# A change to a kernel

A Trainium2 kernel in raw Bass. Each change is traced through the code before it is run; then its result is given, and at the end why.

## The inputs

From the reference program:

~~~python
D_MODEL = 1024
BATCH = 1
SEQ = 512
DEPTH = 2
HEAD_DIM = 64
BLOCK = 128
EPS = 1e-6
NEG = -1e30
A_HEADS = 4
A_QK_DIM = 2 * HEAD_DIM
A_V_DIM = 2 * HEAD_DIM
B_HEADS = 8
B_KV_HEADS = 2
B_HALF_WINDOW = 128
C_PATTERNS = ((128, 1), (512, 4), (2048, 16))
C_HEADS_PER_GROUP = 4
C_HEADS = C_HEADS_PER_GROUP * len(C_PATTERNS)
D_HEADS = 12
D_Q_LORA = 384
D_KV_LORA = 256
D_NOPE = 64
D_ROPE = 32
D_V = 64
ROPE_THETA = 10000.0
NUM_BUCKETS = 32
MAX_DISTANCE = 1024
N_BIAS_HEADS = A_HEADS + B_HEADS
D_FF = -(-8 * D_MODEL // (3 * 256)) * 256
AB_IN = A_HEADS * (2 * A_QK_DIM + A_V_DIM) + (B_HEADS + 2 * B_KV_HEADS) * HEAD_DIM
AB_OUT = A_HEADS * A_V_DIM + B_HEADS * HEAD_DIM
CD_IN = 3 * C_HEADS * HEAD_DIM + D_Q_LORA + D_KV_LORA + D_ROPE
CD_OUT = C_HEADS_PER_GROUP * HEAD_DIM + D_HEADS * D_V
kernel_name = 'hybrid_diff_swa_dilated_mla_encoder'
_drawn_inputs = setup_inputs
def setup_inputs(seed: int = 0) -> dict:
    key = jax.random.key(seed)
    ks = jax.random.split(key, 24)
    f = jnp.float32
    ne = (DEPTH + 1) // 2
    no = DEPTH // 2
    def w(k, shape, fan_in):
        return jax.random.normal(k, shape, f) * fan_in ** -0.5
    def gain(k, shape):
        return 1.0 + 0.05 * jax.random.normal(k, shape, f)
    return {
        'x': jax.random.normal(ks[0], (BATCH, SEQ, D_MODEL), f),
        'bias_table': 0.3 * jax.random.normal(ks[1], (NUM_BUCKETS, N_BIAS_HEADS), f),
        'attn_norm': gain(ks[2], (DEPTH, D_MODEL)),
        'ffn_norm': gain(ks[3], (DEPTH, D_MODEL)),
        'final_norm': gain(ks[4], (D_MODEL,)),
        'ab_w_in': w(ks[5], (ne, D_MODEL, AB_IN), D_MODEL),
        'ab_lambda_q1': 0.1 * jax.random.normal(ks[6], (ne, HEAD_DIM), f),
        'ab_lambda_k1': 0.1 * jax.random.normal(ks[7], (ne, HEAD_DIM), f),
        'ab_lambda_q2': 0.1 * jax.random.normal(ks[8], (ne, HEAD_DIM), f),
        'ab_lambda_k2': 0.1 * jax.random.normal(ks[9], (ne, HEAD_DIM), f),
        'ab_subln': gain(ks[10], (ne, A_V_DIM)),
        'ab_sink': 0.5 * jax.random.normal(ks[11], (ne, B_HEADS), f),
        'ab_w_o': w(ks[12], (ne, AB_OUT, D_MODEL), AB_OUT),
        'cd_w_in': w(ks[13], (no, D_MODEL, CD_IN), D_MODEL),
        'cd_q_norm': gain(ks[14], (no, D_Q_LORA)),
        'cd_w_q_b': w(ks[15], (no, D_Q_LORA, D_HEADS * (D_NOPE + D_ROPE)), D_Q_LORA),
        'cd_kv_norm': gain(ks[16], (no, D_KV_LORA)),
        'cd_w_kv_b': w(ks[17], (no, D_KV_LORA, D_HEADS * (D_NOPE + D_V)), D_KV_LORA),
        'cd_w_o': w(ks[18], (no, CD_OUT, D_MODEL), CD_OUT),
        'ffn_w_gate': w(ks[19], (DEPTH, D_MODEL, D_FF), D_MODEL),
        'ffn_w_up': w(ks[20], (DEPTH, D_MODEL, D_FF), D_MODEL),
        'ffn_w_down': w(ks[21], (DEPTH, D_FF, D_MODEL), D_FF),
    }
def setup_inputs(seed=0):
    import zlib
    import numpy as np
    out = dict(_drawn_inputs(seed))
    spreads = {}
    factors = {'ab_lambda_q1': 3.417,
     'ab_lambda_k2': 8.0,
     'ab_sink': 8.0,
     'cd_q_norm': 8.0,
     'cd_kv_norm': 6.124}
    for name, (base, spread) in spreads.items():
        noise = np.random.default_rng([zlib.crc32(name.encode()), seed]).standard_normal(out[name].shape)
        drawn = base * np.exp(spread * noise) if base else spread * noise
        out[name] = __import__('jax').numpy.asarray(drawn.astype(out[name].dtype))
    for name, factor in factors.items():
        out[name] = (out[name] * factor).astype(out[name].dtype)
    return out
~~~

## The kernel

This version passes the check below. Parts that the changes do not touch are left out, as marked.

~~~python
import math
from contextlib import ExitStack
import numpy as np
import concourse.bass as bass
from concourse import mybir
F32 = mybir.dt.float32
F32R = mybir.dt.float32r
ALU = mybir.AluOpType
ACT = mybir.ActivationFunctionType
AX = mybir.AxisListType
P = 128
T = 512
DM = 1024
KC = DM // P
TB = T // P
D_FF = 2816
FC = D_FF // P
DOWN_HALF = FC // 2
HD = 64
# ... lines 20 to 25 left out
A_HEADS, B_HEADS = 4, 8
D_HEADS, D_NOPE, D_ROPE = 12, 64, 32
# ... lines 28 to 30 left out
A_UNITS = 3 * A_HEADS
U_KB, U_VB, U_QB = A_UNITS, A_UNITS + 1, A_UNITS + 2
N_AB = A_UNITS + 2 + 4
U_WO0 = N_AB
U_GU0 = U_WO0 + KC
U_DN0 = U_GU0 + 2 * FC
U_C = U_DN0 + 2 * KC
# ... lines 38 to 40 left out
U_D = U_LAT + N_LAT
U_WO1 = U_D + D_HEADS
# ... lines 43 to 45 left out
VECS = ((1024, 1, 1 << 20, 0, 4), (512, 1, 128, 4, 8), (384, 1, 64, 0, 4), (256, 4, 64, 4, 4), (256, 4, 127, 8, 4))
# ... lines 47 to 53 left out
def build_program(nc, io):
    with ExitStack() as ctx:
# ... lines 56 to 59 left out
        def sem(name):
            return ctx.enter_context(nc.semaphore(name))
# ... lines 62 to 70 left out
        sc = sb("sc", [P, 4, T])
        pn = sb("pn", [P, 2, T])
        tq = sb("tq", [P, 2, T + P])
        bias = sb("bias", [P, 2, 1024])
        og = sb("og", [P, 3, T])
# ... lines 76 to 87 left out
        row_sum = sb("row_sum", [P, 32])
        inv_sum = sb("inv_sum", [P, 8])
        sink_exp = sb("sink_exp", [P, 8])
# ... lines 91 to 108 left out
        v_ab = region(R0 + 4096, 2, 2, TB, P)
        pt_ab = region(R0 + 6144, 2, 2, TB, T)
        g_bank = [pb("g0"), pb("g1")]
        s_bank = [pb("s0"), pb("s1")]
        t_bank = [pb("t0"), pb("t1")]
        o_bank = pb("o_bank")
# ... lines 115 to 118 left out
        unit_done = sem("unit_done")
# ... lines 120 to 129 left out
        x_added = sem("x_added")
# ... lines 131 to 140 left out
        proj_t = sem("proj_t")
# ... lines 142 to 144 left out
        scored = sem("scored")
        shift_ready = sem("shift_ready")
        exp_done = sem("exp_done")
        recip_done = sem("recip_done")
        part_done = sem("part_done")
        p_ready = sem("p_ready")
# ... lines 151 to 157 stand in the diff
        oc_lo = sem("oc_lo")
        silu_done = sem("silu_done")
        silu_in = sem("silu_in")
        up_scaled = sem("up_scaled")
        h_ready = sem("h_ready")
        h_hi = sem("h_hi")
# ... lines 164 to 192 left out
        def load_unit(sp, u, slot, name=None, first=None, j=None):
            if name is None:
                src, first = unit_source(u)
# ... lines 196 to 203 left out
            sp.dma_start(raw[:, slot, 0:src.shape[2]], at).then_inc(raw_loaded[slot], 16)
        def prep_hi(act, u, slot, tiles, half=None):
            half = u // 2 if half is None else half
            act.wait_ge(raw_loaded[slot], 16 * half + 16)
# ... lines 208 to 210 left out
            act.activation(w_hi[:, slot, 0:n], raw[:, slot, 0:n], ACT.Copy).then_inc(w_hi_done, 1)
# ... lines 212 to 216 left out
        def three(pe, out, l_hi, l_lo, r_hi, r_lo, first, last):
            pe.matmul(out, l_hi, r_hi, start=first, stop=False)
            pe.matmul(out, l_lo, r_hi, start=False, stop=False)
            return pe.matmul(out, l_hi, r_lo, start=False, stop=last)
        def wtile(slot, kc):
            return w_hi[:, slot, kc * P:(kc + 1) * P], w_lo[:, slot, kc * P:(kc + 1) * P]
        def pe_stat(pe, n, acc):
            if n >= 1:
                pe.wait_ge(bc_used, n)
            for b in range(TB):
                mm = pe.matmul(m_bank[:, b:b + 1], acc[:, b * P:(b + 1) * P], ones[:, 0:1], start=True, stop=True)
            mm.then_inc(stat_ready, 1)
        def dve_mean(dve, n, count):
            dve.wait_ge(stat_ready, n + 1)
            dve.tensor_scalar(mean_sq[:, :], m_bank[:, 0:TB], 1.0 / count, EPS, ALU.mult, ALU.add).then_inc(ms_ready, 1)
# ... lines 232 to 234 left out
        def dve_diag(dve, n, diag):
            dve.wait_ge(inv_ready, n + 1)
            dve.tensor_tensor(diag.rearrange("p (b t) -> p b t", b=TB),
                              ident[:, :].unsqueeze(1).broadcast_to([P, TB, P]),
                              inv_rms[:, :].unsqueeze(2).broadcast_to([P, TB, P]), ALU.mult).then_inc(diag_ready, 1)
# ... lines 240 to 242 left out
        def act_chunk(act, k, m, par, gain, with_xg=True, first_two=False):
            act.wait_ge(x_added, 8 * k + m + 1)
# ... lines 245 to 254 left out
            act.activation(tq[:, par, 0:T], chunk(xT, m), ACT.Square).then_inc(sq_done, 1)
# ... lines 256 to 259 left out
        def dve_chunk_lo(dve, k, m, gain):
            dve.wait_ge(xg_hi_done, 8 * k + m + 1)
            g = gains[:, gain + m:gain + m + 1] if isinstance(m, int) else gains[:, bass.ds(m + gain, 1)]
            dve.scalar_tensor_tensor(xg_chunk(1, m), chunk(xT, m), g, xg_chunk(0, m).bitcast(F32),
                                     ALU.mult, ALU.subtract).then_inc(xg_lo_done, 1)
        def pool_acc_start(pool, k):
            if k >= 1:
                pool.wait_ge(stat_ready, NORM_AT[k - 1] + 1)
            if k in (1, 3):
                pool.wait_ge(p_ready, (AB_TILES, ALL_TILES)[k // 2])
            pool.memset(sc[:, 3, :], 0.0).then_inc(acc_added, 1)
        def pool_acc(pool, k, m, par):
            pool.wait_ge(sq_done, 8 * k + m + 1)
            pool.wait_ge(acc_added, 9 * k + m + 1)
            pool.tensor_tensor(sc[:, 3, :], sc[:, 3, :], tq[:, par, 0:T], ALU.add).then_inc(acc_added, 1)
        NORM_AT = [0, 1 + A_HEADS, 2 + A_HEADS, 5 + A_HEADS, 6 + A_HEADS]
        def kind_ab(u):
            return "qkv"[u % 3] if u < A_UNITS else {U_KB: "k", U_VB: "v"}.get(u, "q")
        def qk_index(u):
            return sum(kind_ab(x) != "v" for x in range(u))
        QK_AB = qk_index(N_AB)
        def slot_ab(u):
            return (u // 3) % 2 if u < A_UNITS else (0 if u < U_QB else (u - U_QB) % 2)
        def b_keys(b):
            return max(0, b - 1), min(TB, b + 2)
# ... lines 285 to 290 stand in the diff
        def a_set(h, b):
            return 5 * h + b + 1
        def b_set(n):
            return A_SETS + n + 1
        def sync_program(sp):
            for n in range(4):
# ... lines 297 to 301 left out
            sp.dma_start(vec_dram[:, 0:n_first], sc[0:NH_BIAS, :, :].rearrange("p a t -> p (a t)")[:, 0:n_first]).then_inc(vec_stored, 16)
            sp.dma_start(vec_dram[:, n_first:VEC_LEN], pn[0:NH_BIAS, 0, :]).then_inc(vec_stored, 16)
            sp.wait_ge(vec_stored, 32)
            def store_rows(v):
                length, _, _, first, heads = VECS[v]
# ... lines 307 to 309 left out
            def load_bias(v, head, slot, width, dst=None):
                length, _, _, first, _ = VECS[v]
                src = bass.AP(rep_dram.tensor, REP_AT[v] + (head - first) * P * length + P - 1,
                              [[length - 1, P], [1, width]])
                sp.dma_start(bias[:, slot, 0:width] if dst is None else dst, src).then_inc(bias_loaded[slot], 16)
# ... lines 315 to 323 left out
            for h in range(A_HEADS):
                for u in range(3 * h + 4, 3 * h + 7):
                    load_unit(sp, u, u % 2)
                if h == 0:
                    sp.wait_ge(rows_stored[1], 16)
                sp.wait_ge(scored, 8 * (h + 1))
                if h + 2 < A_HEADS:
                    load_bias(0, h + 2, h % 2, 896)
                else:
                    e = h + 2 - A_HEADS
                    load_bias(1, b_head(e), e % 2, 384)
            u = 3 * A_HEADS + 4
            for e in range(B_HEADS):
                if u < U_WO0 + 2:
                    load_unit(sp, u, u % 2)
                    u += 1
                if e + 2 < B_HEADS:
                    sp.wait_ge(scored, 8 * A_HEADS + 4 * (e + 1))
                    load_bias(1, b_head(e + 2), e % 2, 384)
            for v in (2, 3, 4):
                sp.wait_ge(rows_stored[v], 16)
            for e in range(2):
                sp_bias_c(sp, load_bias, e)
            stream_loop(sp, "w_o0", U_WO0, U_WO0 + 2, U_GU0)
            stream_loop(sp, "w_gu0", U_GU0, U_GU0, U_DN0)
# ... lines 349 to 351 left out
        def stream_loop(sp, name, first, u0, u1):
            assert (u1 - u0) % 2 == 0
            with sp.Fori(0, (u1 - u0) // 2) as i:
                for s in range(2):
                    load_unit(sp, i * 2 + (u0 + s), (u0 + s) % 2, name, first, i * 2 + (u0 - first + s))
# ... lines 357 to 381 left out
        def pool_qk_lo(pool, i, u, dst):
            pool.wait_ge(qk_hi, i + 1)
            pool.tensor_tensor(dst[1], tq[:, u % 2, 0:T], dst[0].bitcast(F32), ALU.subtract).then_inc(qk_lo, 1)
# ... lines 385 to 387 left out
        def pool_evac_ab(pool, u):
            prep_lo(pool, u + 2, u % 2, KC)
            if kind_ab(u) != "v":
                pool_qk_lo(pool, qk_index(u), u, qk_dst(u))
        def pool_oc_lo(pool, c, src, before=0):
            pool.wait_ge(oc_hi, before + c + 1)
            pool.tensor_tensor(oc[:, 1, c, :], src, oc[:, 0, c, :].bitcast(F32), ALU.subtract).then_inc(oc_lo, 1)
        def pool_ab(pool):
            pool_root(pool, 0)
            pool_evac_ab(pool, 0)
            pool_evac_ab(pool, 1)
            pool_evac_ab(pool, 2)
            for h in range(A_HEADS):
                for b in range(TB):
                    if b >= 1:
                        pool_evac_ab(pool, 3 * (h + 1) + b - 1)
                    if h >= 1 and b == 1:
# ... lines 405 to 428 stand in the diff
            pool_acc_start(pool, k)
            with pool.Fori(0, KC // 2) as i:
                for s in range(2):
                    prep_lo(pool, i * 2 + (u0 + s + 2), (u0 + s) % 2, KC)
                    pool_acc(pool, k, i * 2 + s, s)
            pool_root_slot(pool, layer, 0)
        def pool_root_slot(pool, layer, which):
            pool_root(pool, NORM_AT[(1, 3)[layer] + which])
        def pool_ffn(pool, layer):
            u0, u1 = ((U_GU0, U_DN0), (U_GU1, U_DN1))[layer]
            k = (2, 4)[layer]
            f0 = FC * layer
            def hidden_lo(f, par):
                pool.wait_ge(h_hi, f + f0 + 1)
                pool.tensor_tensor(hid_chunk(1, f), pn[:, par, :], hid_chunk(0, f).bitcast(F32),
# ... lines 444 to 473 left out
        def scalar_program(act):
# ... lines 475 to 477 left out
            act.dma_start(og[0:NB + 1, 0, :], io["one_hot"][:, VEC_AT[3]:VEC_LEN]).then_inc(consts_loaded, 16)
            act.dma_start(gains[:, :], io["gains"]).then_inc(consts_loaded, 16)
            act.dma_start(sink[:, :], bass.AP(io["sink"].tensor, 0, [[0, P], [1, B_HEADS]])).then_inc(consts_loaded, 16)
            act.dma_start(og[:, 1, 0:4 * HD], bass.AP(io["lambdas"].tensor, 0, [[0, P], [1, 4 * HD]])).then_inc(consts_loaded, 16)
# ... lines 482 to 493 left out
        def act_evac_ab(act, u):
            prep_hi(act, u + 2, u % 2, KC)
            if kind_ab(u) != "v":
                act.wait_ge(proj_t, u + 1)
                act.activation(qk_dst(u)[0], tq[:, u % 2, 0:T], ACT.Copy).then_inc(qk_hi, 1)
        def act_exp(act, s, bias_col=None):
            act.activation(sc[:, s % 4, :], sc[:, s % 4, :], ACT.Exp, scale=-1.0, bias=neg_max[:, s % 8:s % 8 + 1],
                           accum_out=row_sum[:, s % 8:s % 8 + 1]).then_inc(exp_done, 1)
        def act_set(act, n, dst, src):
            act.wait_ge(t_ready, n + 1)
            act.activation(dst, src, ACT.Copy).then_inc(pt_hi, 1)
        def bank3(bank, blocks, width=P):
            return bank[:, 0:blocks * width].rearrange("p (a t) -> p a t", a=blocks)
        def act_ab(act):
            act_evac_ab(act, 0)
            act_evac_ab(act, 1)
            act_evac_ab(act, 2)
            for h in range(A_HEADS):
                for b in range(TB):
# ... lines 513 to 517 left out
                        act_o_norm(act, h - 1)
                    if b == 0:
                        act_set(act, a_set(h, -1), v_ab[:, h % 2, 0, :, :], bank3(t_bank[a_set(h, -1) % 2], TB))
                    if b >= 1:
                        act_evac_ab(act, 3 * (h + 1) + b - 1)
                    if h >= 2 and b == 0:
                        act.wait_ge(pv_done, h - 1)
# ... lines 525 to 531 stand in the diff
                    ks, ke = b_keys(b)
                    w = (ke - ks) * P
                    head = j + 4 * hd
                    act.wait_ge(shift_ready, n + 1)
                    act.activation(sc[:, s % 4, 0:w], sc[:, s % 4, 0:w], ACT.Exp, scale=-1.0,
                                   bias=neg_max[:, s % 8:s % 8 + 1], accum_out=row_sum[:, s % 8:s % 8 + 1])
                    act.activation(sink_exp[:, s % 8:s % 8 + 1], neg_max[:, s % 8:s % 8 + 1], ACT.Exp,
                                   bias=sink[:, head:head + 1]).then_inc(exp_done, 1)
# ... lines 540 to 560 stand in the diff
            if h >= 1:
                act.wait_ge(oc_lo, h)
            act.activation(og[:, 1, :], o_bank[:, :], ACT.Square)
            act.activation(og[:, 0, :], o_bank[:, :], ACT.Copy).then_inc(o_copied, 1)
        def act_oc_a(act, h):
            act.wait_ge(bc_used, 2 + h)
            act.activation(oc[:, 0, h, :], og[:, 1, :], ACT.Copy).then_inc(oc_hi, 1)
        def act_o_b(act, e):
            act.wait_ge(pv_done, A_HEADS + e + 1)
            if e % 2 == 0:
                act.wait_ge(oc_lo, A_HEADS + e // 2)
            half = e % 2
            act.activation(og[half * HD:(half + 1) * HD, 0, :], o_bank[0:HD, :], ACT.Copy).then_inc(o_copied, 1)
            if half:
                act.wait_ge(o_copied, A_HEADS + e + 1)
                act.activation(oc[:, 0, A_HEADS + e // 2, :], og[:, 0, :], ACT.Copy).then_inc(oc_hi, 1)
        def act_wo(act, layer):
            k = (1, 3)[layer]
            u0 = (U_WO0, U_WO1)[layer]
# ... lines 580 to 592 left out
        def act_ffn(act, layer):
            u0, u1 = ((U_GU0, U_DN0), (U_GU1, U_DN1))[layer]
# ... lines 595 to 597 left out
            def hidden(f, par, u, tiles, half=None):
                prep_hi(act, u, u0 % 2, tiles, half and half[0])
                act.wait_ge(silu_in, f + f0 + 1)
                act.activation(sc[:, par, :], tq[:, 0, 0:T], ACT.Silu).then_inc(silu_done, 1)
# ... lines 602 to 605 left out
                act.activation(hid_chunk(0, f), pn[:, par, :], ACT.Copy).then_inc(h_hi, 1)
# ... lines 607 to 630 left out
        def vector_program(dve):
# ... lines 632 to 649 left out
            for m in range(KC):
                if m % 2 == 0:
                    dve.wait_ge(x_loaded[m // 2], 16)
                dve.sem_inc(x_added, 1)
# ... lines 654 to 663 left out
        def dve_evac_ab(dve, u):
            dve.wait_ge(unit_done, u + 1)
            if u >= 2 and kind_ab(u - 2) != "v":
                dve.wait_ge(qk_lo, qk_index(u - 2) + 1)
            scale = HD ** -0.5 if kind_ab(u) == "q" else 1.0
            dve.scalar_tensor_tensor(tq[:, u % 2, 0:T], g_bank[u % 2][:, :], scale, rstd[:, :],
                                     ALU.mult, ALU.mult).then_inc(proj_t, 1)
        def dve_set(dve, n, dst_lo, src, dst_hi):
            dve.wait_ge(pt_hi, n + 1)
            dve.tensor_tensor(dst_lo, src, dst_hi.bitcast(F32), ALU.subtract).then_inc(t_free, 1)
        def score(dve, s, width, bank, bias_ap):
            dve.wait_ge(s_ready, s + 1)
            dve.tensor_tensor_reduce(out=sc[:, s % 4, 0:width], in0=bank[:, 0:width], in1=bias_ap, scale=-1.0, scalar=BIG,
                                     op0=ALU.add, op1=ALU.min, accum_out=neg_max[:, s % 8:s % 8 + 1]).then_inc(scored, 1)
        def dve_ab(dve):
            for u in range(3):
                dve_evac_ab(dve, u)
            for h in range(A_HEADS):
                dve.wait_ge(bias_loaded[h % 2], 16 * (h // 2 + 1))
                for b in range(TB):
# ... lines 684 to 687 left out
                    dve.wait_ge(exp_done, 2 * n + 2)
                    dve.reciprocal(inv_sum[:, c:c + 2], row_sum[:, c:c + 2]).then_inc(recip_done, 1)
                    dve.wait_ge(recip_done, n + 1)
                    s1 = (2 * n + 1) % 4
                    dve.tensor_scalar(sc[:, s1, :], sc[:, s1, :], inv_sum[:, c + 1:c + 2], lam[:, 4:5], ALU.mult,
                                      ALU.mult).then_inc(part_done, 1)
                    dve.wait_ge(part_done, n + 1)
                    dve.scalar_tensor_tensor(pn[:, n % 2, :], sc[:, s1 - 1, :], inv_sum[:, c:c + 1], sc[:, s1, :],
                                             ALU.mult, ALU.add).then_inc(p_ready, 1)
                    if b == 0:
                        k = a_set(h, -1)
                        dve_set(dve, k, v_ab[:, h % 2, 1, :, :], bank3(t_bank[k % 2], TB), v_ab[:, h % 2, 0, :, :])
                    if b >= 1:
                        dve_evac_ab(dve, 3 * (h + 1) + b - 1)
                    if h >= 1 and b == 1:
                        dve_mean(dve, h, P)
                    if h >= 1 and b == 2:
                        dve_diag(dve, h, og[:, 2, :])
                    if h >= 1 and b == 3:
                        dve_o_norm(dve, h - 1)
# ... lines 708 to 714 stand in the diff
                    ks, ke = b_keys(b)
                    w = (ke - ks) * P
                    head = e // 2 + 4 * (e % 2)
                    c = s % 8
                    if b == 0:
                        dve.wait_ge(bias_loaded[e % 2], 16 * ((A_HEADS + e) // 2 + 1))
                    j0 = (ks - b + 1) * P
                    score(dve, s, w, s_bank[s % 2], bias[:, e % 2, j0:j0 + w])
# ... lines 723 to 735 stand in the diff
                if n == 1:
                    dve_mean(dve, A_HEADS, P)
                if n == 2:
# ... lines 739 to 754 stand in the diff
                                     ALU.mult).then_inc(bc_used, 1)
        def dve_panel(dve, k, m, u_last, bank, gain, with_xg=True):
            dve.wait_ge(unit_done, u_last + 1)
            dve.tensor_tensor(chunk(xT, m), bank[:, :], chunk(xT, m), ALU.add).then_inc(x_added, 1)
            dve.wait_ge(x_added, 8 * k + m + 1)
            if with_xg:
                dve_chunk_lo(dve, k, m, gain)
        def dve_wo(dve, layer):
            k = (1, 3)[layer]
            u0 = (U_WO0, U_WO1)[layer]
            gain = (G_FFN0, G_FFN1)[layer]
            with dve.Fori(0, KC // 2) as i:
                for s in range(2):
                    dve_panel(dve, k, i * 2 + s, i * 2 + (u0 + s), g_bank[s], gain)
# ... lines 769 to 774 left out
        def dve_ffn(dve, layer):
            u0, u1 = ((U_GU0, U_DN0), (U_GU1, U_DN1))[layer]
# ... lines 777 to 780 left out
            def hidden(f, par, u, first=False):
# ... lines 782 to 784 left out
                dve.tensor_tensor(tq[:, 0, 0:T], g_bank[0][:, :], rstd[:, :], ALU.mult).then_inc(silu_in, 1)
# ... lines 786 to 788 left out
                dve.tensor_tensor(tq[:, 1, 0:T], g_bank[1][:, :], rstd[:, :], ALU.mult).then_inc(up_scaled, 1)
# ... lines 790 to 793 left out
                dve.tensor_tensor(pn[:, par, :], sc[:, par, :], tq[:, 1, 0:T], ALU.mult).then_inc(h_ready, 1)
# ... lines 795 to 816 left out
        def unit_step(pe, u, kc, tiles, bank, rhs, slot, free=None, chunks=None):
            if kc == 0:
                pe.wait_ge(w_lo_done, u + 1)
                if free is not None:
                    pe.wait_ge(*free)
            if chunks is not None:
                pe.wait_ge(xg_lo_done, chunks + kc + 1)
            w_h, w_l = wtile(slot, kc)
            mm = three(pe, bank[:, :], w_h, w_l, rhs[0][:, kc, :], rhs[1][:, kc, :], kc == 0, kc == tiles - 1)
            if kc == tiles - 1:
                mm.then_inc(unit_done, 1)
        xg_parts = (xg[:, 0], xg[:, 1])
        oc_parts = (oc[:, 0], oc[:, 1])
        def ab_step(pe, u, kc):
            unit_step(pe, u, kc, KC, g_bank[u % 2], xg_parts, u % 2,
                      free=(proj_t, u - 1) if u >= 2 else None, chunks=0 if u == 0 else None)
        def pe_set(pe, n, src, blocks, identity=None):
            if n >= 2:
                pe.wait_ge(t_free, n - 1)
            bank = t_bank[n % 2]
            for c in range(blocks):
                mm = pe.transpose(bank[:, c * P:(c + 1) * P], src(c), ident[:, :])
            mm.then_inc(t_ready, 1)
        def pe_ab(pe):
# ... lines 841 to 849 left out
            for h in range(A_HEADS):
                pe.wait_ge(qk_lo, 2 * h + 2)
                for b in range(TB):
                    n = 4 * h + b
                    for m in range(2):
# ... lines 855 to 858 left out
                        cols = slice(b * P, (b + 1) * P)
                        q, k = q_ab[rows, h % 2], k_ab[rows, h % 2]
                        three(pe, s_bank[s % 2][:, :], q[:, 0, cols], q[:, 1, cols], k[:, 0, :], k[:, 1, :],
                              True, True).then_inc(s_ready, 1)
                    for step in range(6 * b, 6 * b + 6):
                        ab_step(pe, 3 * (h + 1) + step // KC, step % KC)
                    if b == 0:
                        if h >= 1:
                            pe_pv_a(pe, h - 1)
                        u = 3 * h + 2
                        pe.wait_ge(proj_t, u + 1)
                        pe_set(pe, a_set(h, -1), lambda c: tq[:, u % 2, c * P:(c + 1) * P], TB)
                    if h >= 1 and b == 1:
                        pe.wait_ge(o_copied, h)
                        pe_stat(pe, h, og[:, 1, :])
                    if h >= 1 and b == 2:
# ... lines 875 to 881 stand in the diff
                    s = 8 * A_HEADS + n
                    ks, ke = b_keys(b)
                    if n % 8 == 0:
                        pe.wait_ge(qk_lo, 10 + j)
                    pe.wait_ge(scored, s - 1)
                    rows, cols, keys = slice(hd * HD, (hd + 1) * HD), slice(b * P, (b + 1) * P), slice(ks * P, ke * P)
# ... lines 888 to 912 stand in the diff
                pe.wait_ge(o_copied, h)
            for kc in range(TB):
                mm = three(pe, o_bank[:, :], v_ab[:, h % 2, 0, kc, :], v_ab[:, h % 2, 1, kc, :],
                           pt_ab[:, h % 2, 0, kc, :], pt_ab[:, h % 2, 1, kc, :], kc == 0, kc == TB - 1)
# ... lines 917 to 939 stand in the diff
            k = (1, 3)[layer]
            for s in range(2):
                for kc in range(KC):
                    unit_step(pe, u0 + s, kc, KC, g_bank[s], xg_parts, (u0 + s) % 2,
                              free=(x_added, 8 * k + 7 + s), chunks=8 * k if s == 0 else None)
                if s == 0:
                    pe.wait_ge(acc_added, 9 * (k + 1))
                    pe_stat(pe, n, sc[:, 3, :])
                else:
                    pe_broadcast(pe, n, sc[:, 2, :])
            with pe.Fori(1, FC) as i:
                for s in range(2):
                    for kc in range(KC):
                        unit_step(pe, i * 2 + (u0 + s), kc, KC, g_bank[s], xg_parts, (u0 + s) % 2,
                                  free=((silu_in, up_scaled)[s], i + FC * layer))
            hid_parts = (hid[:, 0], hid[:, 1])
            def down(u, s, par, free, panel0=False):
                slot = (u1 + s) % 2
                pe.wait_ge(w_lo_done, u + 1)
                if s == 0:
                    pe.wait_ge(*free)
                for kc in range(DOWN_HALF):
# ... lines 962 to 965 left out
                    mm = three(pe, g_bank[par][:, :], w_h, w_l, hid_parts[0][:, c, :], hid_parts[1][:, c, :],
                               c == 0, c == FC - 1)
                mm.then_inc(unit_done, 1)
# ... lines 969 to 992 left out
        T_AB = N_AB
# ... lines 994 to 1035 left out
        def sp_bias_c(sp, load_bias, e):
            c, hd = e // 2, e % 2
            p, g = c // 3, c % 3
            head, slot = 4 * g + 2 * p + hd, e % 2
# ... lines 1040 to 1043 left out
            if g == 0:
                length = VECS[2][0]
                src = bass.AP(rep_dram.tensor, REP_AT[2] + head * P * length + P - 1, [[length - 1, P], [0, TB], [1, 2 * P]])
                sp.dma_start(bias[:, slot, :].rearrange("p (b j) -> p b j", b=TB), src).then_inc(bias_loaded[slot], 16)
            else:
                load_bias(2 + g, head, slot, P)
        def sp_layer1(sp, load_bias):
            sp.wait_ge(h_lo, FC)
            sp.dma_start(pn[:, 0, :], io["comb_select"]).then_inc(select_loaded, 16)
# ... lines 1053 to 1069 left out
        def c_step(pe, u, kc):
            j = u - U_C
            free = (proj_t, T_AB + j - 1) if j >= 2 else (x_added, 8 * 2 + 7 + j)
            unit_step(pe, u, kc, KC, g_bank[j % 2], xg_parts, u % 2, free=free, chunks=16 if j == 0 else None)
        def pe_layer1(pe):
# ... lines 1075 to 1083 left out
            for t in range(len(C_TILE_LIST)):
# ... lines 1085 to 1091 left out
                for i, b in enumerate(blocks):
# ... lines 1093 to 1098 left out
                    mm = three(pe, out, *args, True, True)
                mm.then_inc(s_ready, 1)
# ... lines 1101 to 1104 left out
                if C_TILE_LIST[t][1] == 0:
                    u = U_C + 3 * c + 2
                    pe.wait_ge(proj_t, T_AB + 3 * c + 3)
# ... lines 1108 to 1113 left out
                pe.wait_ge(exp_done, s + 1)
# ... lines 1115 to 1118 left out
            for c in range(N_LAT):
# ... lines 1120 to 1126 left out
                if c == 4:
                    pe.wait_ge(mix_done, 6)
                    pe.wait_ge(lat_acc, 1)
                    pe_stat(pe, 7, sc[:, 1, :])
                if c == 5:
                    pe_broadcast(pe, 7, sc[:, 2, :])
                if c == 6:
                    pe.wait_ge(lat_acc, 2)
                    pe_stat(pe, 8, sc[:, 0, :])
            pe_broadcast(pe, 8, sc[:, 2, :])
            for kc in range(D_TILES):
                d_step(pe, 0, kc)
            pe.wait_ge(proj_t, PROJ_D + 2)
            pe_set(pe, SET_D, lambda x: tq[:, 1, x * P:(x + 1) * P], TB)
            pe_head_d(pe, 0, 0)
            pe_head_d(pe, 1, 1)
            with pe.Fori(1, D_HEADS // 2 - 2) as i:
                for par in range(2):
                    pe_head_d(pe, i * 2 + par, par)
# ... lines 1146 to 1152 stand in the diff
            pe.wait_ge(acc_added, 45)
            pe_stat(pe, NORM_AT[4], sc[:, 3, :])
            pe_broadcast(pe, NORM_AT[4], sc[:, 2, :])
        PROJ_D = T_AB + N_C + N_LAT
        def pe_pv_c(pe, t):
            c, g, hd, blocks = c_tile(t)
            pe.wait_ge(t_free, c_sets["t", t] + 1)
            pe.wait_ge(o_copied, PV_C + t)
            cols = slice(hd * HD, (hd + 1) * HD)
            v, pt = v_c[:, c % 2], pt_c[t % 2]
            for i, b in enumerate(blocks):
                out = o_bank[0:HD, b * P:(b + 1) * P]
                for x in range(2 if g == 0 else 1):
                    j = (2 * i + x) if g == 0 else i
                    mm = three(pe, out, v[:, 0, b + x, cols], v[:, 1, b + x, cols],
                               pt[0][:, j * P:(j + 1) * P], pt[1][:, j * P:(j + 1) * P], x == 0, g != 0 or x == 1)
            mm.then_inc(pv_done, 1)
        def pe_comb(pe, p, step):
            if step == 0:
                pe.wait_ge(select_loaded, 16)
                pe.wait_ge(exp_done, S_C + C_TILE_AT[3 * (p + 1)])
# ... lines 1174 to 1177 left out
                for g in (1, 2):
                    for b in range(TB):
                        i = (g - 1) * TB + b
                        mm = pe.matmul(m_bank[:, i * 16:(i + 1) * 16], pn[:, 0, b * P:(b + 1) * P],
                                       stats_v[:, p, :, g, :, :], start=True, stop=True)
                mm.then_inc(comb_mm, 1)
            if step < 3:
                for hd in range(2):
                    pe.wait_ge(comb_diag, 6 * p + 2 * step + hd + 1)
                    mm = pe.matmul(m_bank[hd * HD:(hd + 1) * HD, :], ones[:, 0:HD], sc[:, 2 + hd, :], start=True, stop=True)
                mm.then_inc(comb_bc, 1)
        def d_step(pe, h, kc):
            u = h + U_D
            slot = (U_D + (h if isinstance(h, int) else 0)) % 2
            return d_step_at(pe, h, kc, slot)
        def d_step_at(pe, h, kc, slot):
            u = h + U_D
            if kc == 0:
                pe.wait_ge(w_lo_done, u + 1)
                pe.wait_ge(qk_lo, QK_LAT + QC + KVC)
                pe.wait_ge(proj_t, h * 2 + PROJ_D)
            w_h, w_l = wtile(slot, kc)
            q = kc < QC
            mm = three(pe, g_bank[0 if q else 1][:, :], w_h, w_l, lat[:, 0, kc, :], lat[:, 1, kc, :],
                       kc in (0, QC), kc in (QC - 1, D_TILES - 1))
            if kc == QC - 1:
                mm.then_inc(q_done, 1)
            if kc == D_TILES - 1:
                mm.then_inc(unit_done, 1)
# ... lines 1207 to 1214 left out
        def pe_set_at(pe, n, bank, src, blocks):
            pe.wait_ge(t_free, n - 1)
            for c in range(blocks):
                mm = pe.transpose(bank[:, c * P:(c + 1) * P], src(c), ident[:, :])
            mm.then_inc(t_ready, 1)
        def d_tile_set(pe, h, par, b):
            pe.wait_ge(p_ready, h * 4 + (AB_TILES + b + 1))
            pe_set_at(pe, set_d(h, b), t_bank[set_d_par(par, b, is_last(h))], lambda x: pn[:, b % 2, x * P:(x + 1) * P], TB)
        def pe_pv_d(pe, h, par):
            pe.wait_ge(t_free, set_d(h, 3) + 1)
            pe.wait_ge(o_copied, h + PV_D)
            for kc in range(TB):
                mm = three(pe, o_bank[0:HD, :], v_d[:, par, 0, kc, :], v_d[:, par, 1, kc, :],
                           pt_d[:, par, 0, kc, :], pt_d[:, par, 1, kc, :], kc == 0, kc == TB - 1)
            mm.then_inc(pv_done, 1)
        def pe_head_d(pe, h, par):
            first, last = isinstance(h, int) and h == 0, is_last(h)
            nslot = (U_D + par + 1) % 2
            pe.wait_ge(qk_lo, h * 2 + (QK_D + 2))
            for b in range(TB):
                s = h * 4 + (S_D + b)
                bank = s_bank[(S_D + b) % 2]
                pe.wait_ge(exp_done, s - 1)
                cols = slice(b * P, (b + 1) * P)
                three(pe, bank[:, :], q_d[:, par, 0, cols], q_d[:, par, 1, cols], k_d[:, par, 0, :], k_d[:, par, 1, :],
                      True, True).then_inc(s_ready, 1)
# ... lines 1241 to 1246 stand in the diff
                    pe_pv_d(pe, h - 1, 1 - par)
                if b == 3 and not last:
                    pe.wait_ge(proj_t, h * 2 + (PROJ_D + 4))
                    pe_set_at(pe, set_d(h, -1), t_bank[set_d_par(par, -1)], lambda x: tq[:, 1, x * P:(x + 1) * P], TB)
                if b >= 1:
                    d_tile_set(pe, h, par, b - 1)
        def act_evac_c(act, u):
            prep_hi(act, u + 2, u % 2, tiles_of(u + 2))
            if kind_c(u) != "v":
                j = u - U_C
                act.wait_ge(proj_t, T_AB + j + 1)
                act.activation(qk_dst_c(u)[0], tq_c[j % 2], ACT.Copy).then_inc(qk_hi, 1)
        def qk_dst_c(u):
            slot = ((u - U_C) // 3) % 2
            if kind_c(u) == "q":
                return q_c[:, slot, 0, :], q_c[:, slot, 1, :]
            return k_c[:, slot, 0, HD:HD + T], k_c[:, slot, 1, HD:HD + T]
        def act_layer1(act):
            for j in range(3):
                act_evac_c(act, U_C + j)
            for t in range(len(C_TILE_LIST)):
# ... lines 1268 to 1274 left out
                ins.then_inc(exp_done, 1)
# ... lines 1276 to 1283 left out
                act.wait_ge(pv_done, PV_C + t - 1)
# ... lines 1285 to 1290 left out
            for c in range(N_LAT):
                u = U_LAT + c
                prep_hi(act, u + 2, u % 2, tiles_of(u + 2))
                if c < QC + KVC:
# ... lines 1295 to 1300 left out
                    act.activation(dst, g_bank[(u - U_C) % 2][:, :], ACT.Square).then_inc(lat_sq, 1)
                    act.wait_ge(proj_t, T_AB + u - U_C + 1)
# ... lines 1303 to 1336 left out
        def act_o_c(act, t):
            c, g, hd, blocks = c_tile(t)
            p = c // 3
            act.wait_ge(pv_done, PV_C + t + 1)
# ... lines 1341 to 1343 left out
            if g == 0:
                cols = slice(blocks[0] * P, blocks[0] * P + 2 * P)
# ... lines 1346 to 1373 left out
        def act_head_d(act, h, par, i=None):
            first, last = isinstance(h, int) and h == 0, is_last(h)
# ... lines 1376 to 1403 left out
        def pool_evac_c(pool, u):
            prep_lo(pool, u + 2, u % 2, tiles_of(u + 2))
            if kind_c(u) != "v":
                i = qk_index_c(u)
                pool.wait_ge(qk_hi, i + 1)
                hi, lo = qk_dst_c(u)
# ... lines 1410 to 1534 left out
        def dve_bias_c(dve, e):
            g, slot = (e // 2) % 3, e % 2
# ... lines 1537 to 1651 left out
        def dve_pt_d(dve, h, par, b):
            n = set_d(h, b)
            bank = t_bank[set_d_par(par, b, is_last(h))]
            cols = slice(b * P, (b + 1) * P)
# ... lines 1656 to 1666 left out
        def dve_head_d(dve, h, par):
            first, last = isinstance(h, int) and h == 0, is_last(h)
# ... lines 1669 to 1742 left out
def panels(w, cols=None):
# ... lines 1744 to 1747 left out
def kernel(x, bias_table, attn_norm, ffn_norm, final_norm, ab_w_in, ab_lambda_q1, ab_lambda_k1,
# ... lines 1749 to 1759 left out
    cols = [o + h * P + ar(P) for h in range(A_HEADS) for o in (0, o1, o2)]
# ... lines 1761 to 1765 left out
    cols = [o + (2 * g + p) * P + ar(P) for p in range(2) for g in range(3) for o in (0, 768, 1536)]
# ... lines 1767 to 1769 left out
    cols += [np.tile(kr, 4), np.tile(kr_swapped, 4)]
# ... lines 1771 to 1790 left out
    for layer in range(2):
# ... lines 1792 to 1804 left out
~~~

## The check

Each version is built for the chip and then run in the instruction-level simulator with its race detector on. The run must end, and the outputs must be finite and agree with the reference within bounds. A version can fail by a data race, a semaphore race, a deadlock, NaN or inf, wrong values, a read of memory that it has not written, or a refusal by the build. The simulator fills memory that was never written with NaN and refuses most reads of bytes that still belong to an earlier tile. The race detector takes semaphore waits and drains, with what follows from them, as order. Queue order serves between TensorE's matmuls and transposes, except in the row-tile case below; on another engine it does not order a compute instruction's write after an earlier compute instruction's read, whatever the distance. It also counts as data races, when nothing orders them, two engines on one PSUM bank and 32-partition quadrant, reads included; two matmuls from different row tiles of one tiling mode into one bank and quadrant; and two Pool instructions in which different Q7 cores both read or both write the same 16 partitions, the cores being counted from each operand's start partition. A wait on an engine's compute instruction covers its earlier compute instructions. Most reads of SBUF or PSUM bytes last written under another tensor's name are refused, padding included.

## Change 1, to the kernel above

~~~diff
--- before.py
+++ after.py
@@ -151,7 +151,6 @@
         t_ready = sem("t_ready")
         pt_hi = sem("pt_hi")
         t_free = sem("t_free")
-        pads_zeroed = sem("pads_zeroed")
         pv_done = sem("pv_done")
         o_copied = sem("o_copied")
         oc_hi = sem("oc_hi")
@@ -285,6 +284,7 @@
         AB_TILES = 4 * A_HEADS + 4 * B_HEADS
         A_SETS = 5 * A_HEADS
         B_TILES = 4 * B_HEADS
+        B_STEPS = B_TILES + 4
         N_PROJ = N_AB + N_C + N_LAT + 2 * D_HEADS
         QK_ALL = QK_AB + 12 + QC + KVC + 1 + 2 * D_HEADS
         ALL_TILES = AB_TILES + TB * D_HEADS
@@ -405,24 +405,17 @@
                         pool_root(pool, h)
                     if h >= 1 and b == 3:
                         pool_oc_lo(pool, h - 1, og[:, 1, :])
-                if h == A_HEADS - 1:
-                    zero_pads(pool, 0)
-            for n in range(B_TILES + 2):
+            for n in range(B_STEPS):
+                if n == 0:
+                    pool_evac_ab(pool, U_QB + 1)
                 if n == 1:
                     pool_root(pool, A_HEADS)
-                if n == 2:
-                    zero_pads(pool, 1)
                 if n == 3:
                     pool_oc_lo(pool, A_HEADS - 1, og[:, 1, :])
-                if n % 8 == 4 and n // 8 < 3:
+                if n in (12, 20):
                     pool_evac_ab(pool, U_QB + 1 + n // 8)
-                if n >= 5 and (n - 5) % 8 == 4:
-                    pool_oc_lo(pool, A_HEADS + (n - 9) // 8, og[:, 0, :])
-        def zero_pads(pool, slot):
-            pool.wait_ge(pv_done, 3 + slot)
-            for kc, lo, hi in ((0, 256, 512), (1, 384, 512), (2, 0, 128)):
-                pool.memset(pt_ab[:, slot, :, kc, lo:hi].bitcast(F32), 0.0)
-            pool.memset(pt_ab[:, slot, :, 3, 0:256].bitcast(F32), 0.0).then_inc(pads_zeroed, 1)
+                if n >= 11 and n % 8 == 3:
+                    pool_oc_lo(pool, A_HEADS + (n - 11) // 8, og[:, 0, :])
         def pool_wo(pool, layer):
             k = (1, 3)[layer]
             u0 = (U_WO0, U_WO1)[layer]
@@ -525,7 +518,17 @@
                     act_set(act, a_set(h, b), pt_ab[:, h % 2, 0, :, b * P:(b + 1) * P], bank3(t_bank[a_set(h, b) % 2], TB))
                     if h >= 1 and b == 3:
                         act_oc_a(act, h - 1)
-            for n in range(B_TILES + 2):
+            for n in range(B_STEPS):
+                if n == 0:
+                    act_evac_ab(act, U_QB + 1)
+                if 2 <= n < B_TILES + 2:
+                    m = n - 2
+                    b = m % 4
+                    ks, ke = b_keys(b)
+                    if b == 0:
+                        act.wait_ge(pv_done, A_HEADS - 1 + m // 4)
+                    act_set(act, b_set(m), pt_ab[:, (m // 4) % 2, 0, ks:ke, b * P:(b + 1) * P],
+                            bank3(t_bank[b_set(m) % 2], ke - ks))
                 if n < B_TILES:
                     s = 8 * A_HEADS + n
                     j, hd, b = n // 8, (n // 4) % 2, n % 4
@@ -540,21 +543,11 @@
                 if n == 0:
                     act_o_norm(act, A_HEADS - 1)
                     act_set(act, b_set(-1), v_ab[:, 0, 0, :, :], bank3(t_bank[b_set(-1) % 2], TB))
-                if n >= 5 and n % 4 == 1:
-                    act_o_b(act, (n - 5) // 4)
-                if n >= 1 and n - 1 < B_TILES:
-                    m = n - 1
-                    b = m % 4
-                    ks, ke = b_keys(b)
-                    if m // 4 < 2 and b == 0:
-                        act.wait_ge(pv_done, A_HEADS - 1 + m // 4)
-                    elif b == 0:
-                        act.wait_ge(pv_done, A_HEADS + m // 4 - 1)
-                    act_set(act, b_set(m), pt_ab[:, (m // 4) % 2, 0, ks:ke, b * P:(b + 1) * P],
-                            bank3(t_bank[b_set(m) % 2], ke - ks))
+                if n >= 7 and n % 4 == 3:
+                    act_o_b(act, (n - 7) // 4)
                 if n == 3:
                     act_oc_a(act, A_HEADS - 1)
-                if n % 8 == 4 and n // 8 < 3:
+                if n in (12, 20):
                     act_evac_ab(act, U_QB + 1 + n // 8)
         def act_o_norm(act, h):
             act.wait_ge(pv_done, h + 1)
@@ -708,7 +701,11 @@
                     k = a_set(h, b)
                     cols = slice(b * P, (b + 1) * P)
                     dve_set(dve, k, pt_ab[:, h % 2, 1, :, cols], bank3(t_bank[k % 2], TB), pt_ab[:, h % 2, 0, :, cols])
-            for n in range(B_TILES + 2):
+            for n in range(B_STEPS):
+                if n == 0:
+                    dve_evac_ab(dve, U_QB + 1)
+                if 1 <= n <= B_TILES:
+                    dve_norm_b(dve, n - 1)
                 if n < B_TILES:
                     e, b = n // 4, n % 4
                     s = 8 * A_HEADS + n
@@ -723,13 +720,6 @@
                     dve.wait_ge(scored, s + 1)
                     dve.tensor_scalar(neg_max[:, c:c + 1], neg_max[:, c:c + 1], neg_sink[:, head:head + 1], None,
                                       ALU.min).then_inc(shift_ready, 1)
-                    dve.wait_ge(exp_done, s + 1)
-                    dve.tensor_tensor(row_sum[:, c:c + 1], row_sum[:, c:c + 1], sink_exp[:, c:c + 1], ALU.add).then_inc(part_done, 1)
-                    dve.wait_ge(part_done, 4 * A_HEADS + n + 1)
-                    dve.reciprocal(inv_sum[:, c:c + 1], row_sum[:, c:c + 1]).then_inc(recip_done, 1)
-                    dve.wait_ge(recip_done, 4 * A_HEADS + n + 1)
-                    dve.tensor_scalar(pn[:, n % 2, 0:w], sc[:, s % 4, 0:w], inv_sum[:, c:c + 1], None,
-                                      ALU.mult).then_inc(p_ready, 1)
                 if n == 0:
                     k = b_set(-1)
                     dve_set(dve, k, v_ab[:, 0, 1, :, :], bank3(t_bank[k % 2], TB), v_ab[:, 0, 0, :, :])
@@ -739,16 +729,27 @@
                     dve_diag(dve, A_HEADS, og[:, 2, :])
                 if n == 3:
                     dve_o_norm(dve, A_HEADS - 1)
-                if 1 <= n <= B_TILES:
-                    m = n - 1
+                if 2 <= n < B_TILES + 2:
+                    m = n - 2
                     b = m % 4
                     ks, ke = b_keys(b)
                     k = b_set(m)
                     cols = slice(b * P, (b + 1) * P)
                     dve_set(dve, k, pt_ab[:, (m // 4) % 2, 1, ks:ke, cols], bank3(t_bank[k % 2], ke - ks),
                             pt_ab[:, (m // 4) % 2, 0, ks:ke, cols])
-                if n % 8 == 4 and n // 8 < 3:
+                if n in (12, 20):
                     dve_evac_ab(dve, U_QB + 1 + n // 8)
+        def dve_norm_b(dve, n):
+            s = 8 * A_HEADS + n
+            ks, ke = b_keys(n % 4)
+            w = (ke - ks) * P
+            c = s % 8
+            dve.wait_ge(exp_done, s + 1)
+            dve.tensor_tensor(row_sum[:, c:c + 1], row_sum[:, c:c + 1], sink_exp[:, c:c + 1], ALU.add).then_inc(part_done, 1)
+            dve.wait_ge(part_done, 4 * A_HEADS + n + 1)
+            dve.reciprocal(inv_sum[:, c:c + 1], row_sum[:, c:c + 1]).then_inc(recip_done, 1)
+            dve.wait_ge(recip_done, 4 * A_HEADS + n + 1)
+            dve.tensor_scalar(pn[:, n % 2, 0:w], sc[:, s % 4, 0:w], inv_sum[:, c:c + 1], None, ALU.mult).then_inc(p_ready, 1)
         def dve_o_norm(dve, h):
             dve.wait_ge(bc_ready, 2 + h)
             dve.scalar_tensor_tensor(og[:, 1, :], og[:, 0, :], sub_gain[:, 0:1], m_bank[:, :], ALU.mult,
@@ -875,7 +876,13 @@
                         pe_broadcast(pe, h, og[:, 2, :])
                     pe.wait_ge(p_ready, n + 1)
                     pe_set(pe, a_set(h, b), lambda c: pn[:, n % 2, c * P:(c + 1) * P], TB)
-            for n in range(B_TILES + 2):
+            for n in range(B_STEPS):
+                if n == 0:
+                    for kc in range(KC):
+                        ab_step(pe, U_QB + 1, kc)
+                    pe_pv_a(pe, A_HEADS - 1)
+                    pe.wait_ge(proj_t, U_VB + 1)
+                    pe_set(pe, b_set(-1), lambda c: tq[:, U_VB % 2, c * P:(c + 1) * P], TB)
                 if n < B_TILES:
                     e, b = n // 4, n % 4
                     j, hd = e // 2, e % 2
@@ -888,25 +895,41 @@
                     q, k = q_ab[rows, j % 2], k_ab[rows, 0]
                     three(pe, s_bank[s % 2][:, 0:(ke - ks) * P], q[:, 0, cols], q[:, 1, cols], k[:, 0, keys], k[:, 1, keys],
                           True, True).then_inc(s_ready, 1)
-                    if j < 3 and n % 8 < 4:
+                    if j in (1, 2) and n % 8 < 4:
                         for kc in (2 * (n % 4), 2 * (n % 4) + 1):
                             ab_step(pe, U_QB + 1 + j, kc)
-                if n == 0:
-                    pe_pv_a(pe, A_HEADS - 1)
-                    pe.wait_ge(proj_t, U_VB + 1)
-                    pe_set(pe, b_set(-1), lambda c: tq[:, U_VB % 2, c * P:(c + 1) * P], TB)
+                for m, kc in wo_ahead_b(n):
+                    wo_tile(pe, 0, m, m, kc)
                 if n == 1:
                     pe.wait_ge(o_copied, A_HEADS)
                     pe_stat(pe, A_HEADS, og[:, 1, :])
                 if n == 2:
                     pe_broadcast(pe, A_HEADS, og[:, 2, :])
-                if n >= 5 and n % 4 == 1:
-                    pe_pv_b(pe, (n - 5) // 4)
+                if n >= 6 and n % 4 == 2:
+                    pe_pv_b(pe, (n - 6) // 4)
                 if 1 <= n <= B_TILES:
                     m = n - 1
                     ks, ke = b_keys(m % 4)
                     pe.wait_ge(p_ready, 4 * A_HEADS + m + 1)
                     pe_set(pe, b_set(m), lambda c: pn[:, m % 2, c * P:(c + 1) * P], ke - ks)
+        AHEAD = [(m, kc) for kcs in (range(KC - 2), (KC - 2,)) for m in range(2) for kc in kcs]
+        def wo_ahead_b(n):
+            first = B_TILES - 8
+            if n < first or n > B_TILES + 2:
+                return []
+            if n < B_TILES:
+                return AHEAD[n - first:n - first + 1]
+            return AHEAD[8 + 2 * (n - B_TILES):8 + 2 * (n - B_TILES) + 2]
+        def wo_tile(pe, layer, m, s, kc):
+            u0 = (U_WO0, U_WO1)[layer]
+            k = (1, 3)[layer]
+            ahead = isinstance(m, int)
+            if ahead and kc == 0:
+                pe.wait_ge(proj_t, (N_AB, N_PROJ)[layer] - 1 + m)
+            if ahead:
+                pe.wait_ge(oc_lo, 8 * layer + kc + 1)
+            unit_step(pe, m + u0, kc, KC, g_bank[s], oc_parts, (u0 + s) % 2,
+                      free=None if ahead else (x_added, m + (8 * k - 1)))
         def pe_pv_a(pe, h):
             pe.wait_ge(t_free, a_set(h, 3) + 1)
             if h >= 1:
@@ -917,23 +940,20 @@
             mm.then_inc(pv_done, 1)
         def pe_pv_b(pe, e):
             pe.wait_ge(t_free, b_set(4 * e + 3) + 1)
-            pe.wait_ge(pads_zeroed, min(e, 1) + 1)
             pe.wait_ge(o_copied, A_HEADS + e)
             cols = slice((e % 2) * HD, (e % 2 + 1) * HD)
-            for kc in range(TB):
-                mm = three(pe, o_bank[0:HD, :], v_ab[:, 0, 0, kc, cols], v_ab[:, 0, 1, kc, cols],
-                           pt_ab[:, e % 2, 0, kc, :], pt_ab[:, e % 2, 1, kc, :], kc == 0, kc == TB - 1)
+            for kc in (0, 3, 1, 2):
+                qs, qe = b_keys(kc)
+                mm = three(pe, o_bank[0:HD, qs * P:qe * P], v_ab[:, 0, 0, kc, cols], v_ab[:, 0, 1, kc, cols],
+                           pt_ab[:, e % 2, 0, kc, qs * P:qe * P], pt_ab[:, e % 2, 1, kc, qs * P:qe * P], kc in (0, 3), kc in (1, 2))
             mm.then_inc(pv_done, 1)
         def pe_wo(pe, layer):
-            u0 = (U_WO0, U_WO1)[layer]
-            k = (1, 3)[layer]
-            pe.wait_ge(oc_lo, 8 * (layer + 1))
-            pe.wait_ge(proj_t, (N_AB, N_PROJ)[layer])
-            with pe.Fori(0, KC // 2) as i:
+            for m in range(2):
+                wo_tile(pe, layer, m, m, KC - 1)
+            with pe.Fori(1, KC // 2) as i:
                 for s in range(2):
                     for kc in range(KC):
-                        unit_step(pe, i * 2 + (u0 + s), kc, KC, g_bank[s], oc_parts, (u0 + s) % 2,
-                                  free=(x_added, i * 2 + (8 * k + s - 1)))
+                        wo_tile(pe, layer, i * 2 + s, s, kc)
         def pe_ffn(pe, layer):
             u0, u1 = ((U_GU0, U_DN0), (U_GU1, U_DN1))[layer]
             n = NORM_AT[(1, 3)[layer]]
@@ -1146,7 +1166,11 @@
             for h in range(D_HEADS - 4, D_HEADS):
                 pe_head_d(pe, h, h % 2)
             last = D_HEADS - 1
+            for m, kc in AHEAD[7:9]:
+                wo_tile(pe, 1, m, m, kc)
             d_tile_set(pe, last, 1, 3)
+            for m, kc in AHEAD[9:]:
+                wo_tile(pe, 1, m, m, kc)
             pe_pv_d(pe, last, 1)
             pe_wo(pe, 1)
             pe_ffn(pe, 1)
@@ -1241,6 +1265,9 @@
                 if not last:
                     for kc in (range(QC), range(QC, D_TILES), (), ())[b]:
                         d_step_at(pe, h + 1, kc, nslot)
+                else:
+                    for m, kc in (AHEAD[0:3], AHEAD[3:5], (), AHEAD[5:7])[b]:
+                        wo_tile(pe, 1, m, m, kc)
                 if b == 0 and not first:
                     d_tile_set(pe, h - 1, 1 - par, 3)
                 if b == 2 and not first:
~~~

### Trace

1. Hunks in order.
 - `pads_zeroed` is removed, and `B_STEPS = B_TILES + 4` = 36 is added.
 - Pool: unit 15 evacuation moves from n=4 to n=0, `zero_pads` goes, and `pool_oc_lo` shifts by two steps.
 - ACT: unit 15 evacuation moves to n=0. The pt_ab copy of tile n-2 moves ahead of the exp, and `act_o_b` moves to n=7, 11, ...
 - DVE: unit 15 evacuation moves to n=0. Normalisation moves into `dve_norm_b`, run for tile n-1, and `dve_set` handles tile n-2.
 - PE: at n=0 all eight steps of unit 15 come first, then `pe_pv_a(3)`, then the transpose set b_set(-1). Wo tiles are issued ahead through `AHEAD`. `pe_pv_b` uses column ranges and the kc order 0, 3, 1, 2.
 - `pe_wo`, the end of layer 1 and `pe_head_d` take the `wo_tile` calls.

2. Constants. A_UNITS = 12, so U_KB = 12, U_VB = 13, U_QB = 14 and N_AB = 18. A_SETS = 20 and b_set(n) = 21+n, so b_set(-1) = 20. Units 16 and 17 are stepped on PE at n=8..11 and 16..19, and evacuated at 12 and 20. `U_QB + 1 + n // 8` gives 16 and 17 there, so those two agree.

3. Unit 15 on PE at n=0. `ab_step(pe, U_QB + 1, kc)` waits for w_lo_done 16 and proj_t >= 14. Unit 15 is prepared by the evacuation of unit 13, at h=3, b=2. proj_t 14 comes from the evacuation of unit 13 itself. Bank g_bank[1] is therefore free, and the eight steps run and raise unit_done to 16.

4. Who still needs tq slot 1 at that moment? Unit 13 is V_B, and its evacuation wrote `tq[:, 1, 0:T]`. Its reader is `pe_set(pe, b_set(-1), lambda c: tq[:, U_VB % 2, ...])`, with U_VB % 2 = 1. After the change this stands on PE behind the eight steps of unit 15 and behind `pe_pv_a(pe, 3)`.
 DVE now runs `dve_evac_ab(dve, 15)` first at n=0. It waits `unit_done, 16`. Its guard is `if u >= 2 and kind_ab(u - 2) != "v"`; kind_ab(13) is "v", so there is no qk_lo wait. It then writes `tq[:, u % 2, 0:T]`, which is slot 1.

5. Does anything order that write against the four transposes?
 - From PE to DVE: unit_done 16 is raised by the last matmul of unit 15. That covers earlier PE work, and the transposes are later.
 - From DVE to PE: `pe_pv_a(3)` waits `t_free, a_set(3, 3) + 1` = 20, raised by DVE at h=3, b=3, before the evacuation of 15. Its o_copied wait is 3, from ACT in the A phase. Next, `pe.wait_ge(proj_t, U_VB + 1)` is proj_t >= 14, already met by unit 13. `pe_set` for n=20 waits t_free >= 19. None of them covers proj_t 16.
 In the version before, unit 15's last step was issued at n=3, after this pe_set at n=0, so unit_done 16 covered the transposes. The move removed that cover. The DVE write and the PE reads of tq slot 1 are unordered. DVE starts as soon as unit 15 ends, while PE still has the twelve PV matmuls ahead of its transposes, so V_B is likely overwritten by Q as well.

6. ACT at n=0: can `act_evac_ab(act, 15)` proceed? It begins with `prep_hi(act, 17, 1, KC)`, which waits raw_loaded[1] >= 16*8+16 = 144, the ninth load in slot 1, hence unit 17. SP's h loop ends with unit 15. At e=0 it loads unit 16, then waits `scored, 8 * A_HEADS + 4 * (e + 1)` = 36, and loads 17 only at e=1. scored 36 needs B tile 3 scored.
 DVE at n=0 scores tile 0 (scored 33), then meets `dve_set(dve, b_set(-1), ...)`, which waits pt_hi 21. The A phase gave 20. The 21st is ACT's `act_set(act, b_set(-1), ...)` at n=0, after the blocked evacuation. The cycle is ACT on SP, SP on DVE, DVE on ACT, so the run would also hang.

7. Which of the two comes first? The accesses of step 5 need neither ACT's n=0 work nor unit 17. The DVE evacuation needs only unit_done 16, and PE's transposes need only counts from the A phase. Both execute before the machine comes to rest in the step 6 cycle, so the conflict is in the run before the hang is.

8. `pe_pv_b` flags. kc=0 writes columns 0..255 with start, and kc=3 writes 256..511 with start, both in o_bank partitions 0..63. The Trainium skill's PSUM page says `first_mm` clears the written bits over the whole 2 KiB bank in the touched quadrants. kc=3's start therefore clears the bits of columns 0..255. kc=1, with start False on 0..383, then overwrites 0..255, and key block 0's share is lost for queries 0..255. On a chip that is a wrong value, met later than both faults above.

9. Zero pads. kc=0 reads pt_ab columns 0..255, kc=1 reads 0..383, kc=2 reads 128..511 and kc=3 reads 256..511. Query tile b writes key blocks b_keys(b), which is the same band, so dropping the memsets leaves no pad read. The only `pads_zeroed` wait printed goes with them.

10. The normalisation delay. PE at tile n waits `scored, s - 1`, and sc has four slots, s % 4. `dve_norm_b(n-1)` reads slot (s-1) % 4 before `score` of tile n writes slot s % 4, so they are different slots. pn[:, n % 2] is rewritten for tile m at DVE step m+1, after `dve_set` of tile m-2 at DVE step m, whose pt_hi follows t_ready. That closes the pn reuse.

11. Wo ahead. AHEAD has 14 + 2 = 16 entries of which the loop at n=24..31 takes 8, and n=32..34 takes 6. range(KC-2) is six values for two m, plus two, so it is 14 entries in all, and the counts fit. `wo_tile` at kc=0 waits proj_t 17 and 18 for the banks, and oc_lo per chunk. In the D tail, slices 0:3, 3:5, 5:7, 7:9 and 9: also cover 14. Nothing here comes earlier than step 5.

12. Weighing. Three faults stand: the unordered tq slot 1 write at B step 0, the ACT, SP and DVE cycle at the same step, and the lost partial sums in `pe_pv_b`. The first two hold on every schedule. The tq conflict involves instructions that both run before the cycle closes, so a race report is expected first. A deadlock is the close second, if the stop is reported ahead of the race. The forecast is a data race between `dve_evac_ab(dve, 15)` and the V_B transposes.

Verdict before the run: it fails with a data race (chance of passing: 2 in 100).

### Result

The version failed with a data race.

~~~text
RaceCondition: Single-core race (core 0)
WRITE(tq) without proper synchronization with prior op READ(tq) which is PE instruction #634, but this WRITE is only synchronized with PE instructions through #621.
Prior Instruction I-5426 :  PE Matmult wait:S[t_free]>=19 out=[dt.float32@t0_set:[[512, 128], [1, 128]]] in=[dt.float32@ident_set:[[128, 128], [1, 128]], dt.float32@tq_set+640:[[1280, 128], [1, 128]]] start_tensor_calc=True stop_tensor_calc=True is_transpose=True tile_size=(128, 128) tile_position=(0, 0) 
Current Instruction I-3091 : DVE TensorScalarPtr wait:S[unit_done]>=16 out=[dt.float32@tq_set+640:[[1280, 128], [1, 512]]] in=[dt.float32@g1_set:[[512, 128], [1, 512]], 0.125, dt.float32@rstd_set:[[512, 128], [1, 512]]] op0=AluOpType.mult reverse0=False op1=AluOpType.mult reverse1=False apply_transpose=False is_tensor_scalar_addr=False is_scalar_tensor_tensor=True is_tensor_tensor_scan=False negate_second_output=False  update:S[proj_t]++1
~~~

## Trying a fix

Step 5 found this: the DVE write waiting `unit_done` 16 covers PE only through #621, while transpose #634 reads `tq_set+640`. The V_B set must precede unit 15's matmuls. Step 6's SP cycle and step 8's `pe_pv_b` start flags need mending as well.

~~~diff
--- before.py
+++ after.py
@@ -333,5 +333,6 @@
                     e = h + 2 - A_HEADS
                     load_bias(1, b_head(e), e % 2, 384)
-            u = 3 * A_HEADS + 4
+            load_unit(sp, U_QB + 2, U_QB % 2)
+            u = U_QB + 3
             for e in range(B_HEADS):
                 if u < U_WO0 + 2:
@@ -879,9 +880,9 @@
             for n in range(B_STEPS):
                 if n == 0:
+                    pe.wait_ge(proj_t, U_VB + 1)
+                    pe_set(pe, b_set(-1), lambda c: tq[:, U_VB % 2, c * P:(c + 1) * P], TB)
                     for kc in range(KC):
                         ab_step(pe, U_QB + 1, kc)
                     pe_pv_a(pe, A_HEADS - 1)
-                    pe.wait_ge(proj_t, U_VB + 1)
-                    pe_set(pe, b_set(-1), lambda c: tq[:, U_VB % 2, c * P:(c + 1) * P], TB)
                 if n < B_TILES:
                     e, b = n // 4, n % 4
@@ -943,8 +944,10 @@
             pe.wait_ge(o_copied, A_HEADS + e)
             cols = slice((e % 2) * HD, (e % 2 + 1) * HD)
-            for kc in (0, 3, 1, 2):
-                qs, qe = b_keys(kc)
-                mm = three(pe, o_bank[0:HD, qs * P:qe * P], v_ab[:, 0, 0, kc, cols], v_ab[:, 0, 1, kc, cols],
-                           pt_ab[:, e % 2, 0, kc, qs * P:qe * P], pt_ab[:, e % 2, 1, kc, qs * P:qe * P], kc in (0, 3), kc in (1, 2))
+            for b in range(TB):
+                ks, ke = b_keys(b)
+                qc = slice(b * P, (b + 1) * P)
+                for kc in range(ks, ke):
+                    mm = three(pe, o_bank[0:HD, qc], v_ab[:, 0, 0, kc, cols], v_ab[:, 0, 1, kc, cols],
+                               pt_ab[:, e % 2, 0, kc, qc], pt_ab[:, e % 2, 1, kc, qc], kc == ks, kc == ke - 1)
             mm.then_inc(pv_done, 1)
         def pe_wo(pe, layer):
~~~

With the V_B set first, `unit_done` 16 covers its transposes, and its `t_free` 19 needs only set 18. Unit 17 is now loaded before the wait for `scored` 36, so ACT can pass step 0; units 18 and 19 also load one head earlier. Each query block in `pe_pv_b` closes its sum before the next start clears bits. The main risk is an ordering in left-out lines, chiefly the loads and the Wo tiles of layer 1. Chance of passing: 77 in 100.

The patched version passed the check.

The run confirms the three hunks together, none of them alone; the patched version was not run on a chip. The patch cures the fault: the V_B reads now stand before the count that DVE waits for. The early unit 15, the dropped pads and the delayed normalisation stay. It gives up doing unit 15's matmuls ahead of the V_B set, and `pe_pv_b`'s wide column ranges become one group per query block.

## Why change 1 failed

The deciding rule is the check's: a wait on an engine's compute instruction covers that engine's earlier compute instructions and nothing later. Before the change, unit 15's last step stood at n=3, behind the V_B set, so `unit_done` 16 covered the set's reads. DVE's evacuation of unit 15 at n=4 also stood behind its own `dve_set` for b_set(-1), whose wait for `pt_hi` 21 follows the transposes through ACT's wait for `t_ready` 21. Moving both the matmuls and the evacuation to the head of n=0 removed both covers.

A chip would be harmed too. The Trainium skill's architecture page calls unsynchronised access to one memory by two engines a real hazard; Q would probably stand where V_B is expected (not run).

The trace in hindsight. Steps 3 to 5 decided it, and the message bears out their two wait values and the PV matmuls that stand between the last covered instruction and the read.

One false statement: step 11, "AHEAD has 14 + 2 = 16 entries". The list has 2 × 6 + 2 = 14, as the same step later says.

Step 6's cycle follows from the code but was not run. The patched version lacks it: unit 17 is loaded at e=0, before the wait for `scored` 36. Step 8's lost sums, also not run, are gone too: each query block's sum is complete before the next start.

The first result settles that the race is reported before any hang; neither run settles anything about steps 6 and 8 as separate faults. Step 4 did not rest on left-out lines.

To carry over. When a unit's matmuls or the evacuation that follows them are moved earlier, recheck every buffer that the evacuation overwrites: some wait that the writer has passed must still follow the last read of the old contents, whether it is the unit's own completion count or an earlier wait of the writer. Look first where a conditional wait is skipped for the predecessor.
